# A change to a kernel

A Trainium2 kernel in raw Bass. Each change is traced through the code before it is run; then its result is given, and at the end why.

## The inputs

From the reference program:

~~~python
D_MODEL = 1024
BATCH = 1
SEQ = 256
DEPTH = 2
GRID_W = 64
CTX_LEN = 256
N_MIXERS = 2
N_ATTN_LAYERS = (DEPTH + N_MIXERS - 1) // N_MIXERS
N_LRU_LAYERS = DEPTH // N_MIXERS
HEAD_DIM = 64
N_HEADS = D_MODEL // HEAD_DIM
N_KV_HEADS = 4
GQA_GROUP = N_HEADS // N_KV_HEADS
WINDOW = 128
BLOCK = 128
ROPE_BASE = 10000.0
D_RNN = 1280
LRU_BLOCK_W = 256
N_LRU_BLOCKS = D_RNN // LRU_BLOCK_W
CONV_W = 4
CONV_LEFT = 2
LRU_C = 8.0
D_FF = 4 * D_MODEL
N_MOD = 6
EPS = 1e-6
NEG_INF = -1e30
DEPTH_2 = 1
N_Q_HEADS = 8
N_KV_HEADS_2 = 2
GQA_GROUP_2 = N_Q_HEADS // N_KV_HEADS_2
ATTN_W = N_Q_HEADS * HEAD_DIM
KV_W = N_KV_HEADS_2 * HEAD_DIM
Q_BLOCK = 128
ROPE_THETA = 10000.0
SSD_HEAD_DIM = 64
SSD_HEADS = 8
SSD_W = SSD_HEADS * SSD_HEAD_DIM
SSD_GROUPS = 2
HEADS_PER_GROUP = SSD_HEADS // SSD_GROUPS
D_STATE = 64
D_CONV = 7
CONV_CH = SSD_W + 2 * SSD_GROUPS * D_STATE
CHUNK = 128
SPLIT_SIZES = (ATTN_W, KV_W, KV_W, SSD_W, CONV_CH, 2 * SSD_HEADS, 2 * D_MODEL)
N_EXPERT_GROUPS = 4
def setup_inputs(seed=0):
    out = dict(first_inputs(seed))
    for name, value in second_inputs(seed + 1).items():
        if name != "x":
            out[name + "_2"] = value
    return out
def setup_inputs(seed=0):
    import zlib
    import numpy as np
    out = dict(_drawn_inputs(seed))
    spreads = {}
    factors = {'attn_sink': 8.0,
     'lru_conv_b': 2.769,
     'lru_b_a': 47.172,
     'lru_b_i': 23.423,
     'b_gate_2': 2.882,
     'q_norm_w_2': 8.0,
     'k_norm_w_2': 7.913,
     'conv_b_2': 3.245,
     'ssd_norm_w_2': 3.311,
     'b_router_group_2': 8.0,
     'b_router_expert_2': 20.876,
     'norm_ffn_w_2': 3.922}
    for name, (base, spread) in spreads.items():
        noise = np.random.default_rng([zlib.crc32(name.encode()), seed]).standard_normal(out[name].shape)
        drawn = base * np.exp(spread * noise) if base else spread * noise
        out[name] = __import__('jax').numpy.asarray(drawn.astype(out[name].dtype))
    for name, factor in factors.items():
        out[name] = (out[name] * factor).astype(out[name].dtype)
    return out
~~~

## The kernel

This version passes the check below. Parts that the changes do not touch are left out, as marked.

~~~python
import math
from contextlib import ExitStack
import numpy as np
import concourse.bass as bass
from concourse import mybir
from concourse.alu_op_type import AluOpType as ALU
ACT = mybir.ActivationFunctionType
F32 = mybir.dt.float32
F32R = mybir.dt.float32r
BF16 = mybir.dt.bfloat16
I32 = mybir.dt.int32
AX = mybir.AxisListType
ds = bass.ds
P = 128
D = 1024
KT = D // P
TX = 256
# ... lines 18 to 42 left out
        self.uses = [0] * 8
        self.full = [0] * 8
        self.entry = {}
    def bank(self, key):
        return self.psum[self.entry[key]["b"]]
    def freed(self, key):
        e = self.entry[key]
        return f"bank{e['b']}_free", e["k"]
class Lane:
    def __init__(self, eng, name, plan):
        self.eng, self.name, self.plan, self.sem = eng, name, plan, plan.sem
# ... lines 54 to 63 left out
    def mark(self, name=None):
        name = name or self.name + "_step"
        c = self.count[name] = self.count.get(name, 0) + 1
        self.last = (name, Affine(c, self.per.get(name, 0), self.trips))
        return self.sem(name), 1
    def own(self):
        return self.at(*self.last)
    def bank_free(self, b):
        return self.at(f"bank{b}_free", Affine(self.plan.uses[b], self.uper.get(b, 0) if self.i is not None else 0))
    def take(self, key, b):
        k, per = self.plan.uses[b], self.uper.get(b, 0) if self.i is not None else 0
        self.plan.uses[b] += 1
        self.plan.entry[key] = {"b": b, "k": Affine(k + 1, per, self.trips)}
        return self.plan.psum[b]
    def fill(self, key):
        pair = self.mark(f"bank{self.plan.entry[key]['b']}_full")
        self.plan.entry[key]["full"] = self.last
        return pair
    def filled(self, key):
        return self.at(*self.plan.entry[key]["full"])
    def free(self, key):
        self.last = self.plan.freed(key)
        return self.sem(self.last[0]), 1
    def freed(self, key):
        return self.at(*self.plan.freed(key))
# ... lines 89 to 126 left out
def build(nc, x, c, ctx_in, c_ctx, ada_w, ada_b, norm_g, mlp_w1, mlp_w2, attn_w_qkv, attn_w_o, attn_sink,
# ... lines 128 to 132 left out
    with ExitStack() as stack:
        slab = {}
        def sb(name, shape, dt=F32):
            slab[name] = -(-nc.sbuf_base // 32) * 32
            return stack.enter_context(nc.sbuf_tensor(name, shape, dt))
# ... lines 138 to 143 left out
        plan = Plan(sem, psum)
# ... lines 145 to 148 left out
        hhi = sb("act_hi", [P, KT, 512], F32R)
        hlo = sb("act_lo", [P, KT, 512], F32R)
# ... lines 151 to 153 left out
        ada_in = [nc.alloc_sbuf_tensor_at(f"ada_rows_in{j}", [P, 2048], F32, offset=at)
                  for j, at in enumerate([slab["ff_hi"], slab["ff_lo"], slab["act_hi"], slab["act_hi"] + 8192,
                                          slab["act_lo"], slab["act_lo"] + 8192]
                                         + [slab[f"{t}{2 * q}"] for t, q in RING_PAIRS])]
        assert all(slab[f"{t}{2 * q + 1}"] == slab[f"{t}{2 * q}"] + 4096 for t, q in RING_PAIRS)
        ADA_BUF = [0, 0, 1, 1, 6, 6, 7, 7] + 3 * [0, 1, 6, 7, 8, 9, 10, 11, 12, 13] + [0, 1, 8, 9, 10, 11, 12, 13, 0, 1]
        WORK = sb("work", [P, 11264])
        tbuf = sb("turn", [P, 2, 512])
# ... lines 162 to 165 left out
        ident = sb("ident", [P, P])
# ... lines 167 to 179 left out
        zc = sb("silu_c", [P, 16])
        sm = sb("softmax_cols", [P, 4, 4])
        small = sb("small_rows", [P, 192])
        scr = sb("scratch_rows", [P, 6, 32])
        coefs = sb("decay_coefs", [P, 2, 20])
        dts = sb("dt_cols", [P, 3, 2, 16])
        wdt = sb("w_dt", [P, KT, 16])
        wrt = sb("w_router", [P, KT, 20])
        wdt_hi, wrt_hi = sb("w_dt_hi", [P, KT, 16], F32R), sb("w_router_hi", [P, KT, 20], F32R)
# ... lines 189 to 194 stand in the diff
        prio = sb("prio", [P, 4])
        iota = sb("slot_numbers", [P, 384])
        first_slot = sb("first_slot", [P, 2, 4])
        order = sb("expert_order", [P, 4], I32)
        def alias(name, off, *shape):
            return nc.alloc_sbuf_tensor_at(name, [P, *shape], F32R, offset=slab["work"] + 4 * off)
        Yhl = alias("y_hi_lo", 2048, 4, D)
        XNH, XNL = alias("xn_hi", 2048, 2, D), alias("xn_lo", 4096, 2, D)
# ... lines 203 to 292 left out
        def landed(ln, u):
            per = unit_step(ln)
            if late(ln, u):
                first, slot = first_expert_unit(), slot_of(ln, u)
# ... lines 297 to 300 left out
        def split_hi(act, n=1):
            for _ in range(n):
# ... lines 303 to 308 left out
                act.eng.activation(whi[u % NRING][:], landing(act, u)[:], ACT.Copy).then_inc(sem("hi_ready"), 1)
                act.unit += 1
        def split_lo(dve, n=1):
            for _ in range(n):
# ... lines 313 to 318 left out
                dve.eng.tensor_tensor(wlo[u % NRING][:], landing(dve, u)[:],
                                      whi[u % NRING][:].bitcast(F32), ALU.subtract).then_inc(sem("lo_ready"), 1)
# ... lines 321 to 331 left out
        def unit_end(pe, ins, key=None):
# ... lines 333 to 336 left out
        def three(pe, ps, wh, wl, ah, al, start, stop, stationary_weights):
            for j, (w, a) in enumerate(((wh, ah), (wh, al), (wl, ah))):
                l, r = (w, a) if stationary_weights else (a, w)
                m = pe.eng.matmul(ps, l, r, start=start and j == 0, stop=stop and j == 2,
                                  skip_group_check=True)
            return m
# ... lines 343 to 346 left out
        PARTS = {"n0b": PAIRS, "n1": PAIRS, "n1b": SINGLES, "n2": SINGLES, "n3": SINGLES}
# ... lines 348 to 354 left out
        def turned_at(tag, what, part, d):
            return sem(f"turned_{what}"), 16 * list(PARTS).index(tag) + KT * part + d + 1
# ... lines 357 to 378 left out
        def turn_act(act, tag, part, shift):
            cols, who = part_cols(tag, part), part if len(PARTS[tag][part]) == 2 else 0
# ... lines 381 to 395 left out
        def turn_dve(dve, tag, part, shift):
            cols = part_cols(tag, part)
# ... lines 398 to 544 left out
        def ada_pe(pe, bank, n=1):
# ... lines 546 to 608 left out
        def mlp_pe(pe, tag, ntt):
            T = ntt * P
            for what in MLP_ORDER:
# ... lines 612 to 621 left out
                else:
                    n, fp = int(what[1]), int(what[2])
                    wh, wl = unit_begin(pe, (2, 512))
                    for tt in range(ntt):
# ... lines 626 to 630 left out
                        for f in range(2):
                            if n == 0 and tt == 0:
                                pe.eng.wait_ge(*pe.at(tag + "_f", Affine(2 * fp + f + 1, 4)))
                            tok = slice(tt * P, (tt + 1) * P)
# ... lines 635 to 639 left out
        def mlp_act(act, tag, ntt, nsplit):
            T = ntt * P
            for m in range(4):
# ... lines 643 to 646 left out
                act.eng.activation(tbuf[:, m % 2, 0:T], ps[:, 0:T], ACT.Relu).then_inc(*act.free((tag, "h", m)))
                act.eng.wait_ge(*act.own())
                act.eng.activation(fhi[:, m, 0:T], tbuf[:, m % 2, 0:T], ACT.Square).then_inc(*act.mark(tag + "_m"))
                split_hi(act, nsplit)
            split_hi(act, 4)
        def mlp_dve(dve, tag, ntt, Y, nsplit):
            T = ntt * P
            for m in range(4):
# ... lines 655 to 658 left out
                dve.eng.tensor_tensor(flo[:, m, 0:T], tbuf[:, m % 2, 0:T],
                                      fhi[:, m, 0:T].bitcast(F32), ALU.subtract).then_inc(*dve.mark(tag + "_f"))
# ... lines 661 to 674 left out
        def release(pe, ins, u, key=None):
# ... lines 676 to 693 left out
        def hidden_act(act, group, idx, tag, part, m, cols):
            act.eng.wait_ge(*act.filled((tag, part, m)))
            if idx >= 2:
                act.eng.wait_ge(*ff_at(group, "lo", idx - 1))
            act.eng.activation(tbuf[:, m % 2, cols], psum[m][:, cols], ACT.Relu).then_inc(*act.free((tag, part, m)))
            act.eng.wait_ge(*act.own())
            act.eng.activation(fhi[:, m, cols], tbuf[:, m % 2, cols], ACT.Square).then_inc(*act.mark("ff_hi"))
        def hidden_dve(dve, group, idx, m, cols):
            dve.eng.wait_ge(*ff_at(group, "hi", idx + 1))
# ... lines 703 to 705 left out
            dve.eng.tensor_tensor(flo[:, m, cols], tbuf[:, m % 2, cols], fhi[:, m, cols].bitcast(F32),
                                  ALU.subtract).then_inc(*dve.mark("ff_lo"))
        def mlp_first_y_pe(pe, tag, group, ntt):
            for n in range(2):
                for fp in range(2):
                    wh, wl = unit_begin(pe, (2, 512))
                    for tt in range(ntt):
# ... lines 713 to 717 left out
                        for f in range(2):
                            half = 2 * tt // ntt
                            if n == 0 and 2 * tt % ntt == 0 and FF[group] >= 4 * half + 4:
                                pe.eng.wait_ge(*ff_at(group, "lo", 4 * half + 2 * fp + f + 1))
                            tok = slice(tt * P, (tt + 1) * P)
# ... lines 723 to 735 left out
        def mlp_last_y_pe(pe, tag, group, tt, views, u0, f0, last):
            for n in range(2):
# ... lines 738 to 741 left out
                for fp in range(2):
# ... lines 743 to 745 left out
                    for f in range(2):
                        if n == 0:
                            pe.eng.wait_ge(*ff_at(group, "lo", f0 + 2 * fp + f + 1))
                        tok = slice(tt * P, (tt + 1) * P)
# ... lines 750 to 776 left out
        FOUR, TWO = [0, 1, 2, 3], [0, 1]
# ... lines 778 to 782 left out
        xn0 = work(0, 4, D)
# ... lines 784 to 795 left out
        def heads(rows, h):
            j, c, a, qt = HALVES[h]
            first = 8 * j + 2 * c + a
            return rows[:, first:first + 5:4]
# ... lines 800 to 814 left out
        yb = work(10240, 2, 512)
        TRI0 = XC[:, 2, :].rearrange("p (d j i) -> p d j i", d=2, j=2)
        TRIr = nc.alloc_sbuf_tensor_at("triangles", [P, 2, 2, TX], F32R, offset=slab["x_and_ctx"] + 8 * D)
# ... lines 818 to 823 stand in the diff
            v = WORK[:, 7680 + 32 * n:7680 + 32 * n + int(np.prod(shape))]
            if len(shape) == 2:
                return v.rearrange("p (a b) -> p a b", a=shape[0])
# ... lines 827 to 842 left out
        def slots(b):
            return (hhi, hlo, slice(TX + P * b, TX + P * b + P)) if b < 2 else (G3H, G3L, slice(0, P))
# ... lines 845 to 849 left out
        def small_loads(e):
            for a, n, src in ((0, 64, q_norm_w_2[0:1, :]), (64, 64, k_norm_w_2[0:1, :]),
                              (128, 16, dt_bias_2.rearrange("l a b -> l (a b)")),
                              (144, 16, a_log_2.rearrange("l a b -> l (a b)")), (160, 8, d_skip_2[0:1, :]),
                              (168, 4, b_router_group_2[0:1, :]), (172, 16, b_router_expert_2[0:1, :])):
                e.dma_start(small[:, a:a + n], src.to_broadcast([P, n])).then_inc(sem("smalls"), 16)
            e.dma_start(wdt[:], w_in_2[0].rearrange("(k p) n -> p k n", p=P)[:, :, 2048:2064]).then_inc(
                sem("w_small"), 16)
            e.dma_start(wrt[:, :, 0:4], w_router_group_2[0].rearrange("(k p) n -> p k n", p=P)).then_inc(
                sem("w_small"), 16)
            e.dma_start(wrt[:, :, 4:20], w_router_expert_2[0].rearrange("(k p) n -> p k n", p=P)).then_inc(
                sem("w_small"), 16)
        def stream_sp(sp):
# ... lines 863 to 932 left out
            first = [sp.eng.value_load(order[0:1, g:g + 1], min_val=0, max_val=12) for g in range(4)]
# ... lines 934 to 957 left out
        def _(t):
# ... lines 959 to 973 left out
            t.transpose(ps[:, 0:P], prow[:, 3, :], ident[:]).then_inc(*pe.fill("params_c"))
            t.wait_ge(sem("stat"), 1)
            t.wait_ge(sem("pick"), 1)
            t.wait_ge(sem("rows"), 16 * len(ROWS))
# ... lines 978 to 985 left out
            def qkv(n):
                for kq in range(4):
                    wh, wl = unit_begin(pe, (2, 512))
                    for tt in range(4):
# ... lines 990 to 995 left out
                        tok = slice(tt * P, (tt + 1) * P)
# ... lines 997 to 1012 left out
                    if n == 0 and kq == 2:
# ... lines 1014 to 1016 left out
                        t.transpose(ps[:, 0:P], prow[:, 2, :], ident[:]).then_inc(*pe.fill("params_l"))
# ... lines 1018 to 1032 left out
            def scores(h):
# ... lines 1034 to 1048 left out
                for i in range(2):
                    rows = slice(64 * i, 64 * i + 64)
# ... lines 1051 to 1103 left out
            for tt in FOUR:
                for n in range(2):
# ... lines 1106 to 1111 left out
                    for kq in range(4):
# ... lines 1113 to 1115 left out
                        tok = slice(tt * P, (tt + 1) * P)
# ... lines 1117 to 1156 left out
            def lru_gelu(n):
# ... lines 1158 to 1160 left out
                for m in (0, 1):
                    wh, wl = unit_begin(pe, (KT, P))
                    for k in range(KT):
                        if n == 0 and m == 0:
                            t.wait_ge(*turned_at("n1", "lo", 0, max(k, 1)))
# ... lines 1166 to 1168 left out
            def lru_rec(n):
                for m in (0, 1):
# ... lines 1171 to 1174 left out
                    for k in range(KT):
                        if n == 0 and m == 0:
                            t.wait_ge(*turned_at("n1", "lo", 1, k))
# ... lines 1178 to 1206 left out
            def lru_out_mm(n, tt, kp, wh, wl):
                for kk in range(2):
# ... lines 1209 to 1212 left out
                    tok = slice(tt * P, (tt + 1) * P)
# ... lines 1214 to 1229 left out
            for tt in TWO:
                for n in range(2):
# ... lines 1232 to 1236 left out
                    else:
                        mm.then_inc(*pe.fill(("lo", n, tt)))
# ... lines 1239 to 1254 left out
            def tok_major(key, units, shape, banks, srch, srcl, kts, cols=512, ready=None):
                k = 0
                for u in range(units):
                    wh, wl = unit_begin(pe, shape)
                    for tt in TWO:
# ... lines 1260 to 1263 left out
                        for kk in range(shape[0]):
                            if ready and tt == 0:
                                t.wait_ge(*ready(k + kk + 1))
                            tok = slice(tt * P, (tt + 1) * P)
                            last = k + kk == kts - 1
                            mm = three(pe, psum[banks[tt]][:, 0:cols], wh[:, kk, :], wl[:, kk, :],
                                       srch(k + kk)[:, tok], srcl(k + kk)[:, tok], k + kk == 0,
# ... lines 1271 to 1275 left out
            def by_tile(key, units, banks, srch, srcl, ready, between=None):
                u0, views = pe.unit, []
                for tt in TWO:
                    if tt and between:
                        between()
                    for n, bank in enumerate(banks[tt]):
# ... lines 1282 to 1284 left out
                        for u in range(units):
# ... lines 1286 to 1288 left out
                            tok = slice(tt * P, (tt + 1) * P)
                            for k in (2 * u, 2 * u + 1):
                                if n == 0 and ready(tt, k):
                                    t.wait_ge(*ready(tt, k))
                                mm = three(pe, psum[bank][:], wh[:, k % 2, :], wl[:, k % 2, :],
                                           srch(k)[:, tok], srcl(k)[:, tok], k == 0, k == KT - 1, False)
# ... lines 1295 to 1298 left out
            def hh_(k):
                return hhi[:, k, 0:TX]
            def hl_(k):
                return hlo[:, k, 0:TX]
# ... lines 1303 to 1319 stand in the diff
                bank = (6, 7, 4, 5, 6, 7)[m]
                if plan.uses[bank]:
                    t.wait_ge(*pe.bank_free(bank))
                ps = pe.take(("xbc", m), bank)
                for k in range(KT):
                    mm = three(pe, ps[:, 0:TX], wh[:, k, :], wl[:, k, :], hh_(k), hl_(k), k == 0, k == KT - 1, True)
# ... lines 1326 to 1328 left out
            def gate_half(n, kq, tt):
# ... lines 1330 to 1340 left out
                tok = slice(tt * P, (tt + 1) * P)
                for kk in range(2):
                    k = 2 * kq + kk
                    mm = three(pe, psum[bank][:], wh[:, kk, :], wl[:, kk, :], hh_(k)[:, tok], hl_(k)[:, tok],
# ... lines 1345 to 1352 left out
            def z_unit(kq):
                wh, wl = unit_begin(pe, (2, 512))
                for tt in TWO:
# ... lines 1356 to 1360 left out
                    tok = slice(tt * P, (tt + 1) * P)
                    for kk in range(2):
                        k = 2 * kq + kk
                        mm = three(pe, psum[tt][:], wh[:, kk, :], wl[:, kk, :], hh_(k)[:, tok], hl_(k)[:, tok],
# ... lines 1365 to 1368 left out
            xbc(0)
            xbc(1)
            for kq in range(4):
# ... lines 1372 to 1378 stand in the diff
                ps = pe.take(("turn2", tt), tt)
                t.wait_ge(sem("tm2"), tt + 1)
                for j in range(4):
                    mm = t.transpose(ps[:, j * P:(j + 1) * P], tm2[:, tt, j * P:(j + 1) * P], ident[:])
                mm.then_inc(*pe.fill(("turn2", tt)))
            if plan.uses[3]:
                t.wait_ge(*pe.bank_free(3))
            ps = pe.take("turnk", 3)
# ... lines 1387 to 1392 stand in the diff
                t.wait_ge(*pe.freed(("turn2", tt)))
            t.wait_ge(*pe.freed("turnk"))
            for b in range(5):
# ... lines 1396 to 1411 left out
                if b:
                    t.wait_ge(sem("p2_norm"), 4 * b)
                    for kt in range(2):
# ... lines 1415 to 1417 left out
                        for hh in range(4):
                            mm = t.transpose(ps[:, hh * P:(hh + 1) * P], prob2[:, hh, kt * P:kt * P + P], ident[:])
# ... lines 1420 to 1465 left out
            for s_ in range(17):
                if s_ < 16:
# ... lines 1468 to 1471 left out
                    for jt in ((0, 1), (1, 0))[d]:
                        at = slice(0, TX) if jt == d else slice(P, TX) if d == 0 else slice(0, P)
                        for j, src in enumerate((dta_hi, dta_lo)):
# ... lines 1475 to 1496 left out
            for d in range(4):
# ... lines 1498 to 1500 left out
                for it in range(2):
                    mm = t.transpose(ps[:, it * P:it * P + P], yb[:, it, d * P:d * P + P], ident[:])
                mm.then_inc(*pe.fill(("turns", d)))
            for n in range(2):
                tok_major(("so", n), 2, (2, 512), [6 - 2 * n, 7 - 2 * n], lambda k: hhi[:, k, TX:512],
                          lambda k: hlo[:, k, TX:512], 4, ready=(lambda n: (sem("s_h"), n)) if n == 0 else None)
            for d in range(KT):
# ... lines 1508 to 1511 left out
                for tt in TWO:
                    mm = t.transpose(ps[:, tt * P:tt * P + P], gt2[:, tt, d * P:d * P + P], ident[:])
                mm.then_inc(*pe.fill(("turnm", d)))
# ... lines 1515 to 1521 stand in the diff
            ps = pe.take("count", 1)
            group = rt(2, 2, 4)
# ... lines 1524 to 1532 left out
            for d in range(KT):
# ... lines 1534 to 1536 left out
                for tt in TWO:
                    for j, src in enumerate((XNH, XNL)):
# ... lines 1539 to 1541 left out
            for tt in TWO:
# ... lines 1543 to 1545 left out
                for b in range(3):
                    mm = t.transpose(ps[:, b * P:b * P + P], SEL[:, tt, b * P:b * P + P].bitcast(F32), ident[:])
# ... lines 1548 to 1597 left out
            def expert_down(p):
                c0 = TX * (p % 2)
                e = SEQ[p]
                for f in range(4):
                    wh, wl = unit_begin(pe, (1, 1024))
                    for n in range(2):
                        at = slice(n * 512, n * 512 + 512)
                        if dense(p):
                            for tt in TWO:
# ... lines 1607 to 1613 left out
                                tok = slice(c0 + tt * P, c0 + tt * P + P)
# ... lines 1615 to 1662 left out
        def _(s):
# ... lines 1664 to 1670 left out
            s.activation(params[:, 3, :], plan.bank("params_c")[:, 0:P], ACT.Copy).then_inc(*act.free("params_c"))
            s.wait_ge(*act.own())
            s.activation(zc[:], params[:, 3, 42:58], ACT.Silu).then_inc(*act.mark("silu_c"))
            norm_act(act, "n0", PAIRS, xn0, lambda g: (sem(("x_in", "ctx_in")[g]), 16))
            s.wait_ge(*act.filled("params"))
            s.activation(params[:, 0:2, :].rearrange("p a b -> p (a b)"), plan.bank("params")[:, 0:2 * P],
                         ACT.Copy).then_inc(*act.free("params"))
# ... lines 1678 to 1697 left out
            s.activation(params[:, 2, :], plan.bank("params_l")[:, 0:P], ACT.Copy).then_inc(*act.free("params_l"))
# ... lines 1699 to 1899 left out
            for tt in TWO:
                s.wait_ge(*act.filled(("q2", 0, tt)))
                ps = plan.bank(("q2", 0, tt))
                s.activation(raw[:, tt, 0:512], ps[:], ACT.Copy).then_inc(*act.mark())
                s.activation(tm2[:, tt, 0:512], ps[:], ACT.Square).then_inc(*act.free(("q2", 0, tt)))
            split_hi(act, 2)
            for tt in TWO:
# ... lines 1907 to 1909 left out
                s.activation(raw[:, tt, 512:640], ps[:, 0:P], ACT.Copy).then_inc(*act.mark("raw"))
                for a in range(2):
                    i = s.activation(vdup2[:, tt, :, a * 64:a * 64 + 64],
                                     ps[:, P:256].rearrange("p (g e) -> p g e", g=2), ACT.Copy)
# ... lines 1914 to 1925 left out
            xbc_tap(0)
            xbc_tap(1)
            split_hi(act, 4)
# ... lines 1929 to 1934 stand in the diff
                s.activation(qT2[:, :, tt * P:tt * P + P], ps[:].rearrange("p (a b) -> p a b", a=4),
                             ACT.Copy).then_inc(*act.free(("turn2", tt)))
            s.wait_ge(*act.filled("turnk"))
            s.activation(kT2[:, :], plan.bank("turnk")[:, 0:TX], ACT.Copy).then_inc(*act.free("turnk"))
            xbc_tap(4)
            xbc_tap(5)
            for b in range(5):
                if b:
                    s.wait_ge(*act.filled(("PT2", b - 1, 0)))
                    ps = plan.bank(("PT2", b - 1, 0))
                    s.activation(pT2[:, 0, :], ps[:], ACT.Copy).then_inc(*act.free(("PT2", b - 1, 0)))
# ... lines 1946 to 1973 left out
            for tt in TWO:
                s.wait_ge(*act.filled(("xs", tt)))
                ps = plan.bank(("xs", tt))
                s.activation(xs[:, tt, :], ps[:], ACT.Copy).then_inc(*act.free(("xs", tt)))
# ... lines 1978 to 1992 left out
            for d in range(4):
# ... lines 1994 to 1997 left out
                s.activation(tbuf[:, d % 2, 0:TX], ps[:, 0:TX], ACT.Copy,
                             scale=params[:, 1, 96 + d:97 + d]).then_inc(*act.free(("turns", d)))
            split_hi(act, 6)
            for d in range(KT):
# ... lines 2002 to 2006 left out
                s.activation(tbuf[:, d % 2, 0:TX], ps[:, 0:TX], ACT.Copy).then_inc(*act.free(("turnm", d)))
            split_hi(act, 8)
            for tt in TWO:
                x_stats_act(act, tt, act.freed(("wo2", 1, tt)), xn0[:, tt, :])
# ... lines 2011 to 2018 stand in the diff
            for d in range(KT):
                s.wait_ge(*act.filled(("gather", d)))
                ps = plan.bank(("gather", d))
                s.activation(hhi[:, d, TX:512], ps[:, 0:TX], ACT.Copy, scale=colA[:, d, 0:1]).then_inc(*act.mark())
                s.activation(G3H[:, d, :], ps[:, TX:384], ACT.Copy, scale=colA[:, d, 0:1]).then_inc(*act.mark("g_hi"))
                if d % 2:
                    split_hi(act, 1)
            for tt in TWO:
                s.wait_ge(*act.filled(("select", tt)))
                ps = plan.bank(("select", tt))
                s.activation(SELT[:, :, tt * P:tt * P + P], ps[:, 0:384].rearrange("p (b t) -> p b t", b=3),
                             ACT.Copy).then_inc(*act.free(("select", tt)))
            split_hi(act, 4)
            def expert_silu(p):
# ... lines 2033 to 2044 left out
                s.activation(tbuf[:, p % 2, :], ps[:], ACT.Silu).then_inc(*act.free(("h", p, 0)))
            def expert_hidden_hi(p):
                c0 = TX * (p % 2)
                if dense(p):
                    for half in range(2):
                        s.wait_ge(*act.freed(("h", p, 1, half)))
                        s.activation(fhi[:, 2 * half:2 * half + 2, c0:c0 + TX],
                                     silu_buf[:, half, :].rearrange("p (m t) -> p m t", m=2),
                                     ACT.Copy).then_inc(*act.mark("e_hi"))
# ... lines 2054 to 2056 left out
                s.activation(fhi[:, :, c0:c0 + P], ps[:].rearrange("p (f t) -> p f t", f=4),
                             ACT.Copy).then_inc(*act.mark("e_hi"))
            def block_hi(b):
                for n in range(2):
# ... lines 2061 to 2064 left out
                    s.activation(Yhl[:, 2 * (b % 2), n * 512:n * 512 + 512], ps[:], ACT.Copy).then_inc(*act.mark("y_hi"))
# ... lines 2066 to 2076 left out
        def _(v):
            dve = Lane(v, "dve", plan)
            def cols(layer, first, gain_row, name):
                for w in range(2):
                    v.scalar_tensor_tensor(out=colA[:, :, w], in0=MC[:, layer, first + 1, :, w], scalar=1.0,
                                           in1=gain(layer, gain_row), op0=ALU.add, op1=ALU.mult).then_inc(*dve.mark())
                v.tensor_copy(colB[:], MC[:, layer, first, :, :]).then_inc(*dve.mark(name))
# ... lines 2084 to 2087 left out
            def log1p_half(n):
# ... lines 2089 to 2101 left out
                                           op1=ALU.mult).then_inc(*dve.mark())
                    v.wait_ge(*dve.own())
                v.scalar_tensor_tensor(out=p, in0=p, scalar=1.0, in1=w, op0=ALU.add, op1=ALU.mult).then_inc(*dve.mark())
                v.wait_ge(*dve.own())
            v.memset(cc[:, 28:29], EPS).then_inc(*dve.mark())
            v.memset(adastat[:], 0.0).then_inc(*dve.mark())
            v.wait_ge(*dve.own())
            v.wait_ge(sem("silu_c"), 1)
            v.tensor_copy(adastat[:, :, 0:2], zc[:].rearrange("p (w k) -> p k w", w=2)).then_inc(*dve.mark("stat"))
            norm_dve(dve, "n0", PAIRS, xn0)
            v.wait_ge(*dve.freed("params"))
            first_ada_dve(dve, 0)
            split_lo(dve, 1)
            for d in range(KT):
# ... lines 2116 to 2118 left out
                v.tensor_copy(hhi[:, d, :], tbuf[:, d % 2, :]).then_inc(*dve.mark())
                v.wait_ge(*dve.own())
                v.tensor_tensor(hlo[:, d, :], tbuf[:, d % 2, :], hhi[:, d, :].bitcast(F32),
                                ALU.subtract).then_inc(*dve.mark("norm_h"))
# ... lines 2123 to 2182 left out
            for h in range(34):
# ... lines 2184 to 2212 left out
                if h >= 3 and h % 2:
# ... lines 2214 to 2217 left out
                    tok = slice(qt * P, qt * P + P)
                    chunks = slice(4 * j + c, 4 * j + c + 3, 2)
                    v.tensor_copy(hhi[:, chunks, tok], ov).then_inc(*dve.mark())
                    v.wait_ge(*dve.own())
                    v.tensor_tensor(hlo[:, chunks, tok], ov, hhi[:, chunks, tok].bitcast(F32),
                                    ALU.subtract).then_inc(*dve.free(("O", b)))
# ... lines 2224 to 2266 left out
            v.wait_ge(*dve.own())
            v.tensor_scalar(coef, ncoef, -8.0, None, ALU.mult).then_inc(*dve.mark())
            v.wait_ge(*dve.own())
            v.tensor_scalar(ncoef, ncoef, 4.0, None, ALU.mult).then_inc(*dve.mark("coef"))
            v.wait_ge(sem("w_small"), 48)
            v.wait_ge(sem("bias_pick"), 1)
            for hi, w, lo in ((wdt_hi, wdt, wdt_lo), (wrt_hi, wrt, wrt_lo)):
                v.tensor_copy(hi[:], w[:]).then_inc(*dve.mark())
                v.wait_ge(*dve.own())
                v.tensor_tensor(lo[:], w[:], hi[:].bitcast(F32), ALU.subtract).then_inc(*dve.mark())
            v.tensor_copy(bias_pick_r[:], bias_pick[:]).then_inc(*dve.mark())
            gate_col(colG, 1, 2, 1)
            gate_col(colH, 1, 5, 3)
            cols(1, 0, 0, "norm_col")
            v.wait_ge(*dve.own())
# ... lines 2282 to 2313 left out
            cols(1, 3, 2, "norm_col")
# ... lines 2315 to 2330 left out
            def lru_conv(n):
                for m in (0, 1):
# ... lines 2333 to 2341 left out
                    v.tensor_tensor(flo[:, o, :], U[n % 2][:, m, :], fhi[:, o, :].bitcast(F32),
                                    ALU.subtract).then_inc(*dve.mark("u_split"))
# ... lines 2344 to 2373 left out
            def lru_out(k):
# ... lines 2375 to 2378 left out
                v.tensor_copy(rnn_tile(hhi, k), SUM[:, k, :]).then_inc(*dve.mark())
                v.wait_ge(*dve.own())
                v.tensor_tensor(rnn_tile(hlo, k), SUM[:, k, :], rnn_tile(hhi, k).bitcast(F32),
                                ALU.subtract).then_inc(*dve.mark("lru_y"))
# ... lines 2383 to 2397 left out
            def lo_gated(tt):
                for n in range(2):
                    v.wait_ge(*dve.freed(("g1a", 0, n)))
                    v.wait_ge(*squared_at("n1b", tt, n))
                    v.tensor_tensor(Y2[:, tt, n * 512:n * 512 + 512], plan.bank(("lo", n, tt))[:],
                                    rows_1[:, 0, n * 512:n * 512 + 512], ALU.mult).then_inc(*dve.free(("lo", n, tt)))
# ... lines 2404 to 2421 left out
            v.tensor_tensor(bias_rows[32:64, :], ada_m[32:64, :], spare_r[32:64, :].bitcast(F32),
                            ALU.subtract).then_inc(*dve.mark("bias_split"))
# ... lines 2424 to 2479 left out
            for m in range(6):
                if m == 2:
                    split_lo(dve, 4)
                if m == 4:
# ... lines 2484 to 2491 left out
                    v.scalar_tensor_tensor(out=scr[:, 0, 0:32], in0=scr[:, 4, 0:32], scalar=2.0,
                                           in1=scr[:, 0, 0:32], op0=ALU.mult, op1=ALU.subtract).then_inc(*dve.mark("dt_abs"))
# ... lines 2494 to 2499 left out
            for b in range(5):
# ... lines 2501 to 2510 left out
                if b:
# ... lines 2512 to 2517 left out
                    tok = slice(qt0 * P, qt0 * P + P)
                    ov = ps[:].rearrange("p (a b t) -> p b a t", a=2, b=2)
                    for par in range(2):
                        r = slice(64 * par, 64 * par + 64)
                        v.tensor_copy(fhi[r, 2 * g0:2 * g0 + 2, tok], ov[r, par]).then_inc(*dve.mark())
# ... lines 2523 to 2536 left out
                if b == 1:
# ... lines 2538 to 2548 left out
                    v.tensor_tensor(dta_lo[:], dta, dta_hi[:].bitcast(F32), ALU.subtract).then_inc(*dve.mark("dta"))
# ... lines 2550 to 2616 left out
            for d in range(4):
                v.wait_ge(*dve.freed(("turns", d)))
                v.tensor_copy(hhi[:, d, TX:512], tbuf[:, d % 2, 0:TX]).then_inc(*dve.mark())
                v.wait_ge(*dve.own())
                v.tensor_tensor(hlo[:, d, TX:512], tbuf[:, d % 2, 0:TX], hhi[:, d, TX:512].bitcast(F32),
                                ALU.subtract).then_inc(*dve.mark("s_h"))
# ... lines 2623 to 2633 left out
            for d in range(KT):
                v.wait_ge(*dve.freed(("turnm", d)))
                v.tensor_copy(hhi[:, d, 0:TX], tbuf[:, d % 2, 0:TX]).then_inc(*dve.mark())
                v.wait_ge(*dve.own())
                v.tensor_tensor(hlo[:, d, 0:TX], tbuf[:, d % 2, 0:TX], hhi[:, d, 0:TX].bitcast(F32),
                                ALU.subtract).then_inc(*dve.mark("m_h"))
# ... lines 2640 to 2647 left out
            for tt in TWO:
                xn_dve(dve, "n3", tt, xn0[:, tt, :])
            for part in range(2):
                turn_dve(dve, "n3", part, False)
            def each(row):
                return row.unsqueeze(2).to_broadcast([P, 2, 4])
            def first_max(dst, src, top, spare):
# ... lines 2655 to 2658 left out
                v.tensor_tensor(dst, dst, prio[:].unsqueeze(1).to_broadcast([P, 2, 4]), ALU.mult).then_inc(*dve.mark())
                v.wait_ge(*dve.own())
                v.tensor_reduce(spare, dst, AX.X, ALU.max).then_inc(*dve.mark())
# ... lines 2662 to 2671 stand in the diff
            v.wait_ge(sem("prio"), 4)
            v.wait_ge(*dve.filled("router"))
            ps = plan.bank("router")
            v.tensor_tensor(L, ps[:, 0:64].rearrange("p (t c) -> p t c", t=2)[:, :, 0:20],
                            small[:, 168:188].unsqueeze(1).to_broadcast([P, 2, 20]), ALU.add).then_inc(*dve.free("router"))
            v.wait_ge(*dve.own())
            first_max(group, L[:, :, 0:4], gm, sp2)
            v.tensor_tensor(logit[:, :, 0:4], L[:, :, 0:4], each(gm), ALU.subtract).then_inc(*dve.mark("r_group"))
            v.wait_ge(*dve.own())
            fine = rt(8, 2, 4, 4)
            for tt in TWO:
                v.tensor_tensor(fine[:, tt], L[:, tt, 4:20].rearrange("p (g k) -> p g k", g=4),
                                group[:, tt, :].unsqueeze(2).to_broadcast([P, 4, 4]), ALU.mult).then_inc(*dve.mark())
# ... lines 2685 to 2690 stand in the diff
            idx, one = rt(12, 4), rt(13, 4)
            v.tensor_scalar(wide, ps[:, 8:12], 128.5, None, ALU.is_gt).then_inc(*dve.mark())
            v.wait_ge(*dve.own())
            v.tensor_reduce(one[:, 0:1], wide, AX.X, ALU.add).then_inc(*dve.mark())
# ... lines 2695 to 2697 left out
            v.tensor_tensor(wide[:, 0:1], wide[:, 0:1], one[:, 0:1], ALU.add).then_inc(*dve.mark())
            v.wait_ge(*dve.own())
            v.wait_ge(sem("slots"), 3)
            v.tensor_tensor_scan(upto, first_slot[:, 1, :], wide, 0.0, ALU.mult, ALU.add).then_inc(*dve.mark())
# ... lines 2702 to 2710 left out
            v.scalar_tensor_tensor(out=base, in0=wide, scalar=128.0 - 1048576.0, in1=first_slot[:, 0, :], op0=ALU.mult,
# ... lines 2712 to 2728 left out
            v.tensor_tensor(logit[:, :, 4], f2, f1, ALU.subtract).then_inc(*dve.mark("r_logit"))
# ... lines 2730 to 2743 left out
            v.tensor_tensor(o1, group, wide.unsqueeze(1).to_broadcast([P, 2, 4]), ALU.mult).then_inc(*dve.mark())
# ... lines 2745 to 2750 left out
            for d in range(KT):
                v.wait_ge(sem("g_hi"), d + 1)
                ps = plan.bank(("gather", d))
                v.scalar_tensor_tensor(out=hlo[:, d, TX:512], in0=ps[:, 0:TX], scalar=colA[:, d, 0:1],
                                       in1=hhi[:, d, TX:512].bitcast(F32), op0=ALU.mult,
                                       op1=ALU.subtract).then_inc(*dve.mark())
                v.scalar_tensor_tensor(out=G3L[:, d, :], in0=ps[:, TX:384], scalar=colA[:, d, 0:1],
                                       in1=G3H[:, d, :].bitcast(F32), op0=ALU.mult,
                                       op1=ALU.subtract).then_inc(*dve.free(("gather", d)))
# ... lines 2760 to 2781 left out
            def expert_hidden_lo(p):
                c0 = TX * (p % 2)
                if dense(p):
                    for half in range(2):
                        v.wait_ge(sem("e_hi"), hidden_count(p - 1) + half + 1)
                        ms = slice(2 * half, 2 * half + 2)
                        v.tensor_tensor(flo[:, ms, c0:c0 + TX], silu_buf[:, half, :].rearrange("p (m t) -> p m t", m=2),
                                        fhi[:, ms, c0:c0 + TX].bitcast(F32), ALU.subtract).then_inc(*dve.mark("e_f"))
# ... lines 2790 to 2792 left out
                v.tensor_tensor(flo[:, :, c0:c0 + P], ps[:].rearrange("p (f t) -> p f t", f=4),
                                fhi[:, :, c0:c0 + P].bitcast(F32), ALU.subtract).then_inc(*dve.free(("T", p)))
# ... lines 2795 to 2803 left out
            def block_lo(b):
                for n in range(2):
# ... lines 2806 to 2808 left out
                    v.tensor_tensor(Yhl[:, 2 * (b % 2) + 1, at], ps[:], Yhl[:, 2 * (b % 2), at].bitcast(F32),
                                    ALU.subtract).then_inc(*dve.free(("y", b, n)))
# ... lines 2811 to 2844 left out
        def _(g):
            pool = Lane(g, "pool", plan)
            g.memset(prow, 0.0).then_inc(*pool.mark("prow_zero"))
            g.memset(ident[:], 0.0).then_inc(*pool.mark())
# ... lines 2849 to 2853 left out
            g.tensor_copy(identb[:], ident[:]).then_inc(*pool.mark("const"))
# ... lines 2855 to 2903 left out
                e.dma_start(prow[r:r + src.shape[0], tile, :], src).then_inc(sem("rows"), 16)
# ... lines 2905 to 2950 left out
~~~

## The check

Each version is built for the chip and then run in the instruction-level simulator with its race detector on. The run must end, and the outputs must be finite and agree with the reference within bounds. A version can fail by a data race, a semaphore race, a deadlock, NaN or inf, wrong values, a read of memory that it has not written, or a refusal by the build. The simulator fills memory that was never written with NaN and refuses most reads of bytes that still belong to an earlier tile.

## Change 1, to the kernel above

~~~diff
--- before.py
+++ after.py
@@ -189,6 +189,11 @@
         wdt_lo = nc.alloc_sbuf_tensor_at("w_dt_lo", [P, KT, 16], F32R, offset=slab["w_dt"])
         wrt_lo = nc.alloc_sbuf_tensor_at("w_router_lo", [P, KT, 20], F32R, offset=slab["w_router"])
         dta_hi, dta_lo = sb("dta_hi", [P, 2, 16], F32R), sb("dta_lo", [P, 2, 16], F32R)
+        NARROW = 80
+        wdt_wide = [nc.alloc_sbuf_tensor_at(f"w_dt_wide_{j}", [P, (KT - 1) * 16 + NARROW], F32R, offset=slab[name])
+                    for j, name in enumerate(("w_dt_hi", "w_dt"))]
+        wrt_wide = [nc.alloc_sbuf_tensor_at(f"w_router_wide_{j}", [P, (KT - 1) * 20 + NARROW], F32R, offset=slab[name])
+                    for j, name in enumerate(("w_router_hi", "w_router"))]
         bias_pick = sb("bias_pick", [P, 4])
         bias_pick_r = sb("bias_pick_r", [P, 4], F32R)
         bias_rows = nc.alloc_sbuf_tensor_at("bias_rows", [P, 512], F32R, offset=slab["ada_sums"])
@@ -818,6 +823,7 @@
         TRI = TRIr[:].bitcast(F32)
         xbT = XC[:, 3, :].rearrange("p (m t) -> p m t", m=4)
         BC = tbuf[:, 0, :].rearrange("p (a t) -> p a t", a=2)
+        dt_rows, router_rows = tbuf[0:16, 1, 0:TX], tbuf[0:20, 0, 0:TX]
         dta, comb, arow = dts[:, 1], dts[:, 0], nsink[:]
         coef, ncoef = coefs[:, 0, :], coefs[:, 1, :]
         def rt(n, *shape):
@@ -1303,17 +1309,24 @@
             by_tile(("q2",), 4, ([4], [5]), hh_, hl_, lambda tt, k: turned_at("n2", "lo", tt, k),
                     lambda: turn_pe(pe, "n2", 1, lambda tt: Y2[:, tt, :]))
             tok_major(("kv2",), 2, (4, 256), [2, 3], hh_, hl_, KT, cols=256)
-            def small_product(key, bank, pitch, cols, wh, wl, ready=None):
+            def small_product(key, bank, n, wide, ready=None):
+                if plan.uses[bank]:
+                    t.wait_ge(*pe.bank_free(bank))
+                ps = pe.take((key, "wide"), bank)
+                for k in range(KT):
+                    if ready:
+                        t.wait_ge(*ready(k))
+                    at = slice(n * k, n * k + NARROW)
+                    mm = three(pe, ps[0:NARROW, 0:TX], wide[0][:, at], wide[1][:, at], hh_(k), hl_(k), k == 0,
+                               k == KT - 1, True)
+                mm.then_inc(*pe.fill((key, "wide")))
+            def small_turn(key, bank, n, rows, pitch):
+                t.wait_ge(*pe.freed((key, "wide")))
                 if plan.uses[bank]:
                     t.wait_ge(*pe.bank_free(bank))
                 ps = pe.take(key, bank)
                 for tt in TWO:
-                    if ready:
-                        t.wait_ge(*ready(tt))
-                    tok = slice(tt * P, (tt + 1) * P)
-                    for k in range(KT):
-                        mm = three(pe, ps[:, tt * pitch:tt * pitch + cols], wh[:, k, :], wl[:, k, :],
-                                   hhi[:, k, tok], hlo[:, k, tok], k == 0, k == KT - 1, False)
+                    mm = t.transpose(ps[:, tt * pitch:tt * pitch + n], rows[:, tt * P:(tt + 1) * P], ident[0:n, 0:n])
                 mm.then_inc(*pe.fill(key))
             def xbc(m):
                 wh, wl = unit_begin(pe, (KT, P))
@@ -1372,7 +1385,7 @@
                 gate_unit(0, kq)
             xbc(2)
             xbc(3)
-            small_product("dt", 2, 16, 16, wdt_hi, wdt_lo)
+            small_product("dt", 2, 16, wdt_wide)
             for tt in TWO:
                 if plan.uses[tt]:
                     t.wait_ge(*pe.bank_free(tt))
@@ -1387,6 +1400,7 @@
             for tt in TWO:
                 mm = t.transpose(ps[:, tt * P:tt * P + P], tm2[:, tt, 512:640], ident[:])
             mm.then_inc(*pe.fill("turnk"))
+            small_turn("dt", 2, 16, dt_rows, 16)
             xbc(4)
             xbc(5)
             for tt in TWO:
@@ -1515,7 +1529,8 @@
             by_tile(("wo2",), 4, ([0, 2], [1, 3]), hh_, hl_, lambda tt, k: None if tt else (sem("m_h"), k + 1))
             turn_pe(pe, "n3", 0, lambda tt: xn0[:, tt, :])
             turn_pe(pe, "n3", 1, lambda tt: xn0[:, tt, :])
-            small_product("router", 0, 32, 20, wrt_hi, wrt_lo, lambda tt: turned_at("n3", "lo", tt, KT - 1))
+            small_product("router", 0, 20, wrt_wide, lambda k: turned_at("n3", "lo", 1, k))
+            small_turn("router", 1, 20, router_rows, 32)
             t.wait_ge(sem("r_group"), 1)
             if plan.uses[1]:
                 t.wait_ge(*pe.bank_free(1))
@@ -1929,6 +1944,8 @@
             gates_out(0)
             xbc_tap(2)
             xbc_tap(3)
+            s.wait_ge(*act.filled(("dt", "wide")))
+            s.activation(dt_rows, plan.bank(("dt", "wide"))[0:16, 0:TX], ACT.Copy).then_inc(*act.free(("dt", "wide")))
             for tt in TWO:
                 s.wait_ge(*act.filled(("turn2", tt)))
                 ps = plan.bank(("turn2", tt))
@@ -2011,8 +2028,11 @@
             s.wait_ge(*norm_at("n3", "col", 1))
             for part in range(2):
                 turn_act(act, "n3", part, False)
-            for tt in TWO:
-                s.activation(XNH[:, tt, :], xn0[:, tt, :], ACT.Copy).then_inc(*act.mark("xn_hi"))
+            s.activation(XNH[:, 0, :], xn0[:, 0, :], ACT.Copy).then_inc(*act.mark("xn_hi"))
+            s.wait_ge(*act.filled(("router", "wide")))
+            s.activation(router_rows, plan.bank(("router", "wide"))[0:20, 0:TX],
+                         ACT.Copy).then_inc(*act.free(("router", "wide")))
+            s.activation(XNH[:, 1, :], xn0[:, 1, :], ACT.Copy).then_inc(*act.mark("xn_hi"))
             s.wait_ge(sem("r_logit"), 1)
             s.activation(rt(5, 2, 5), rt(5, 2, 5), ACT.Exp).then_inc(*act.mark("r_exp"))
             CAP["act"] = TOTAL[0]
@@ -2662,10 +2682,11 @@
                 v.wait_ge(*dve.own())
                 v.tensor_tensor(dst, dst, each(spare), ALU.is_equal).then_inc(*dve.mark())
                 v.wait_ge(*dve.own())
-            for tt in TWO:
+            def xn_low(tt):
                 v.wait_ge(sem("xn_hi"), tt + 1)
                 v.tensor_tensor(XNL[:, tt, :], xn0[:, tt, :], XNH[:, tt, :].bitcast(F32),
                                 ALU.subtract).then_inc(*dve.mark("xn_lo"))
+            xn_low(0)
             L, group, o1, weight = rt(0, 2, 20), rt(2, 2, 4), rt(3, 2, 4), rt(4, 2, 4)
             logit, o2, spare = rt(5, 2, 5), rt(6, 2, 4), rt(7, 8)
             gm, f1, f2, sp2 = spare[:, 0:2], spare[:, 2:4], spare[:, 4:6], spare[:, 6:8]
@@ -2685,6 +2706,7 @@
             v.wait_ge(*dve.own())
             v.tensor_reduce(weight, fine.rearrange("p t g k -> p t k g"), AX.X, ALU.add).then_inc(*dve.mark())
             v.wait_ge(*dve.own())
+            xn_low(1)
             v.wait_ge(*dve.filled("count"))
             ps = plan.bank("count")
             wide, upto, slot = rt(9, 4), rt(10, 4), rt(11, 2, 4)
~~~

### Trace

1. The diff, in order.
   - Allocation: `wdt_wide` (F32R, 7·16+80 = 192 columns) over `w_dt_hi` and `w_dt`; `wrt_wide` (7·20+80 = 220 columns) over `w_router_hi` and `w_router`. No new space.
   - Views: `dt_rows` = `tbuf[0:16, 1, 0:256]`, `router_rows` = `tbuf[0:20, 0, 0:256]`.
   - PE: `small_product` makes weights stationary, writes `ps[0:80, 0:256]`; `small_turn` transposes rows back.
   - PE calls: dt wide in bank 2, its turn after `turnk` in bank 2; router wide in bank 0, its turn in bank 1.
   - ACT: a copy to `dt_rows` after `xbc_tap(3)`; a copy to `router_rows` between the two `XNH` copies.
   - DVE: the `XNL` loop becomes `xn_low(0)` early and `xn_low(1)` before the count.

2. Do the wide views read bytes nobody wrote? The slabs are allocated consecutively: `wdt` 512 B, `wrt` 640 B, `wdt_hi` 512 B, `wrt_hi` 640 B, `dta_hi` 128 B, `dta_lo` 128 B. All are multiples of 32, so no gap arises; `wdt_lo` and `wrt_lo` are aliases.
   - `wdt_wide[0]`: 128 floats of `wdt_hi`, then 64 of the 160 in `wrt_hi`.
   - `wdt_wide[1]`: 128 of `wdt_lo`, then 64 of `wrt_lo`.
   - `wrt_wide[1]`: 160 of `wrt_lo`, then 60 of the 128 in `wdt_hi`.
   - `wrt_wide[0]`: 160 of `wrt_hi`, then 32 of `dta_hi` and 28 of the 32 in `dta_lo`.

   The weights are split by `v.tensor_copy(hi[:], w[:])` and the subtract into `lo[:]`, over whole tensors, before the layer-1 `cols(1, 0, 0, "norm_col")`. `dta_lo[:]` is written whole at `b == 1` of the second attention, long before the router. All 192 and 220 columns are therefore written.

3. Column ranges: k = 0 for dt reads 0:80, k = 4 reads 64:144, k = 7 reads 112:192. For the router, k = 7 reads 140:220. Each slice starts at block k, so output rows 0..15 (or 0..19) are the wanted product, and the remaining rows up to 79 mix other blocks. ACT reads only `[0:16]` and `[0:20]`, so those rows do not reach a result.

4. Are these reads ordered after their writers? For dt, the PE has already passed `turned_at("n2", "lo", tt, k)` in `by_tile(("q2",)...)`; DVE signals these after the splits on its strict FIFO queue. The extra bytes of `wrt_hi` and `wrt_lo` come from the same loop. For `dta_hi`/`dta_lo`, the router follows waits on n3 turning, which DVE issues after `mark("dta")`. No later printed write of these slabs exists.

5. Legality: stationary [128, 80], moving [128, 256], output 80 partitions by 256 fp32 = 1 KiB, inside one bank. `start` holds only at k = 0, j = 0 and all 24 matmuls name the same output, so accumulation is sound: the Trainium skill's PSUM page has the first matmul clear bits and the rest add. The transposes take [16, 128] with `ident[0:16, 0:16]`, or 20 rows, all from partition 0; output is [128, n] at `tt * pitch`. Router columns 20..31 stay unwritten, but DVE slices `[:, :, 0:20]`.

6. Bank 2 for dt. `take((key, "wide"), 2)` gives entry count K+1; ACT frees it. `small_turn` waits `pe.freed((key, "wide"))`, then `bank_free(2)`, which is the same count K+1, then takes it as K+2 under the key `"dt"`. The DVE consumer goes by that key, and later users wait `bank_free`. One increment per use, in a chain; no ambiguous wait follows.

7. Bank 0 and 1 for the router. The wide product waits `bank_free(0)`; the turn waits ACT's free of bank 0, then `bank_free(1)`. DVE reads `plan.bank("router")`, now bank 1, and frees through `dve.free("router")`. The `count` product waits `r_group` and `bank_free(1)`, so it comes after that read. Its printed `if plan.uses[1]` covers the new occupant.

8. Does the router wait cover both token halves? `ready(k)` is `turned_at("n3", "lo", 1, k)` = 16·4 + 8·1 + k + 1: 73 at k = 0, 77 at k = 4, 80 at k = 7. Count 73 includes all 8 of part 0 and tile 0 of part 1, and a low part follows its high part. `hh_(k)` and `hl_(k)` span exactly both halves.

9. Is `tbuf` free? `router_rows`: ACT waits on the wide fill, which needs `turned_lo` 80, so DVE is past its `m_h` reads. The next printed writer of slot 0 is `expert_silu`, far behind the transposes. `dt_rows`: slot 1's earlier use is finished by the same argument; `BC` sits in slot 0. The next printed writer is `turns` at d = 1, after a later PE fill; the Trainium skill says matmuls complete in program order. The bodies of `xbc_tap` and `gates_out` are left out, so another use of slot 1 there is not visible.

10. Could dt deadlock? PE order is now wide, `turn2`, `turnk`, `small_turn`, `xbc(4)`. ACT copies `dt_rows` before it drains `turn2`, and the wide fill precedes both. DVE's use near `m == 4` waits for a fill that now stands behind `tm2` and banks 0, 1 and 3. If DVE produced `tm2` only after its dt wait, a cycle would form; those lines are left out. `turn2` already stood before `xbc(4)`, and the printed DVE m loop takes tiles m = 0..3 before the dt work, so nothing printed makes that cycle.

11. Router circularity: ACT does `XNH[0]`, waits for the wide fill, copies, then does `XNH[1]`. PE's wide product needs DVE's turning, which is issued before `xn_low(0)`. `xn_low(0)` needs only `xn_hi` 1. `xn_low(1)` waits 2, which ACT reaches without DVE's router work. Counting waits PE `r_group`, marked before `xn_low(1)`. The chain ends. `xn_lo` still reaches 2.

12. Same-engine hazards in DVE: `xn_low(1)` sits after `dve.own()`, and the following instruction waits for `count`. It writes `XNL` at work 4096..6143, away from the `rt` rows at 7680 onward. `weight` was already waited for.

13. Weighing. The riskiest new access is the read past `w_router_hi` into `dta_hi` and `dta_lo`; it is closed by the full writes at `b == 1` and by the discarded rows. What remains is the unseen use of `tbuf` slot 1 and the place of `tm2` on DVE. The forecast is a pass.

Verdict before the run: it passes the check (chance of passing: 77 in 100).

### Result

The version read memory that it had not written, or went out of bounds.

~~~text
RuntimeError: Attempt to read data for sbuf tensor w_dt_wide_0_65 (id: 79) accessed memory that's potentially conflicting with
  - w_dt_hi (line 137, 
~~~

## Trying a fix

The message refuses a read through `w_dt_wide_0` because bytes still belong to `w_dt_hi`, the tensor allocated by `sb` at line 137; the rest of the list is cut. DVE fills those bytes with `v.tensor_copy(hi[:], w[:])` under the name `w_dt_hi`, and `small_product` reads them through `wide[0][:, at]`, a second tensor at the same address. Step 2 proved the bytes written, not written under the name that reads them. The `wdt_wide` allocation set it off; its `w_dt` partner and both `wrt_wide` tensors repeat the slip. A repair has to give writer and reader one tensor. Since the router's low span runs into the high dt weights and its high span into `dta_hi` and `dta_lo`, two separate owners would not do: one tensor must cover all 640 columns.

~~~diff
--- before.py
+++ after.py
@@ -186,13 +186,16 @@
         wdt = sb("w_dt", [P, KT, 16])
         wrt = sb("w_router", [P, KT, 20])
-        wdt_hi, wrt_hi = sb("w_dt_hi", [P, KT, 16], F32R), sb("w_router_hi", [P, KT, 20], F32R)
-        wdt_lo = nc.alloc_sbuf_tensor_at("w_dt_lo", [P, KT, 16], F32R, offset=slab["w_dt"])
-        wrt_lo = nc.alloc_sbuf_tensor_at("w_router_lo", [P, KT, 20], F32R, offset=slab["w_router"])
-        dta_hi, dta_lo = sb("dta_hi", [P, 2, 16], F32R), sb("dta_lo", [P, 2, 16], F32R)
+        sb("w_split_tail", [P, 352], F32R)
+        assert slab["w_router"] == slab["w_dt"] + 512 and slab["w_split_tail"] == slab["w_dt"] + 1152
+        w_split = nc.alloc_sbuf_tensor_at("w_split", [P, 640], F32R, offset=slab["w_dt"])
+        wdt_lo = w_split[:, 0:128].rearrange("p (k n) -> p k n", k=KT)
+        wrt_lo = w_split[:, 128:288].rearrange("p (k n) -> p k n", k=KT)
+        wdt_hi = w_split[:, 288:416].rearrange("p (k n) -> p k n", k=KT)
+        wrt_hi = w_split[:, 416:576].rearrange("p (k n) -> p k n", k=KT)
+        dta_hi = w_split[:, 576:608].rearrange("p (a b) -> p a b", a=2)
+        dta_lo = w_split[:, 608:640].rearrange("p (a b) -> p a b", a=2)
         NARROW = 80
-        wdt_wide = [nc.alloc_sbuf_tensor_at(f"w_dt_wide_{j}", [P, (KT - 1) * 16 + NARROW], F32R, offset=slab[name])
-                    for j, name in enumerate(("w_dt_hi", "w_dt"))]
-        wrt_wide = [nc.alloc_sbuf_tensor_at(f"w_router_wide_{j}", [P, (KT - 1) * 20 + NARROW], F32R, offset=slab[name])
-                    for j, name in enumerate(("w_router_hi", "w_router"))]
+        wdt_wide = [w_split[:, o:o + (KT - 1) * 16 + NARROW] for o in (288, 0)]
+        wrt_wide = [w_split[:, o:o + (KT - 1) * 20 + NARROW] for o in (416, 128)]
         bias_pick = sb("bias_pick", [P, 4])
         bias_pick_r = sb("bias_pick_r", [P, 4], F32R)
~~~

Every split weight is now written and read as `w_split`. The spans are 288:480, 0:192, 416:636 and 128:348, all inside 640 columns and written before use. Space is unchanged: the 352-column tail replaces 1408 bytes. The first low write takes only the `w_dt` bytes, so `w_router` should stay readable. Risks are left-out lines that index the `dta` names, and the unseen `tbuf` and `tm2` uses that the first fault may have hidden; a pass remains likelier. Chance of passing: 76 in 100.

The patched version passed the check.

The run confirms that one owner for the split weights satisfies the check; it was not run on a chip. The patch only quiets the check: the same values are written and read at the same addresses, and no order is added. It gives up the separate tensors. "two separate owners would not do" is too strong: one tensor per half, each with 60 written columns after its router weights, would keep each span inside its owner.

## Why change 1 failed

The rule comes from the check's text: the simulator "refuses most reads of bytes that still belong to an earlier tile". Ownership goes by the tensor name that wrote the bytes. Before the change each weight operand was written and read under one name, the alias `wdt_lo` included.

On a chip (not run) the addresses already hold the split weights, DVE's writes precede the reads through the turning semaphores, and neighbouring columns reach only output rows that are never copied out.

The trace in hindsight. Step 2 went wrong. It asked "Do the wide views read bytes nobody wrote?" and concluded "All 192 and 220 columns are therefore written". Its byte counts are right, but it never asked under which name the bytes were written.

A search of the diff for a write through `wdt_wide` or `wrt_wide` would have shown the fault: there is none. The older alias `w_dt_lo` over `w_dt` differs in exactly this, since DVE writes `lo[:]` before PE reads it.

Step 13 repeats the error: it calls the reach into `dta_hi` and `dta_lo` the riskiest access and closes it by "the full writes at `b == 1`". Those writes are also under other names. Moreover, the first wide read needs no reach past the end, because columns 0:80 stay inside the 128 columns of `w_dt_hi`.

The counts in step 8 (73, 77, 80) recount correctly.

To carry over. When a change lays a new tensor name over bytes already filled under another name, check that the bytes read through the new name are first written through it. Under this checker, correct bytes and correct order are not enough.
